# A change to a kernel

A Trainium2 kernel in Tile for eight cores. Each change is traced through the code before it is run; then its result is given, and at the end why.

## The inputs

From the reference program:

~~~python
D_MODEL = 1024
BATCH = 1
SEQ = 1024
DEPTH = 1
MIX_WIDTH = D_MODEL
GDN_WIDTH = MIX_WIDTH // 2
GDN_HEAD_DIM = 64
GDN_HEADS = GDN_WIDTH // GDN_HEAD_DIM
GDN_CHUNK = 64
CONV_K = 5
SGU_WIDTH = MIX_WIDTH - GDN_WIDTH
SGU_GROUPS = 4
SGU_GROUP_DIM = SGU_WIDTH // SGU_GROUPS
SGU_CHUNK = 128
FF_DIM = 4 * D_MODEL
EPS = 1e-6
SPLIT_SIZES = (GDN_WIDTH, GDN_WIDTH, GDN_WIDTH, GDN_WIDTH,
               GDN_HEADS, GDN_HEADS, GDN_HEADS, GDN_HEADS,
               SGU_WIDTH, SGU_WIDTH)
SPLIT_POINTS = tuple(int(s) for s in np.cumsum(SPLIT_SIZES)[:-1])
IN_COLS = sum(SPLIT_SIZES)
kernel_name = "hybrid_gdn_sgu_encoder_block"
_first_inputs = setup_float32
_narrow_inputs = setup_float32
~~~

The reference program's inputs, by name, type and shape, before any split over the cores:

~~~text
x: bfloat16 [1, 1024, 1024]
norm_mix: bfloat16 [1, 1024]
w_in: bfloat16 [1, 1024, 3104]
conv_w: bfloat16 [1, 5, 1536]
a_log_fwd: bfloat16 [1, 8]
dt_bias_fwd: bfloat16 [1, 8]
a_log_bwd: bfloat16 [1, 8]
dt_bias_bwd: bfloat16 [1, 8]
gdn_norm: bfloat16 [1, 64]
sgu_v_norm: bfloat16 [1, 4, 128]
sgu_w: bfloat16 [1, 4, 128, 128]
sgu_b: bfloat16 [1, 4, 128]
sgu_out_norm: bfloat16 [1, 4, 128]
w_out: bfloat16 [1, 1024, 1024]
norm_ffn: bfloat16 [1, 1024]
w_ff1: bfloat16 [1, 1024, 4096]
w_ff2: bfloat16 [1, 4096, 1024]
norm_final: bfloat16 [1024]
~~~

## The kernel

This version passes the check below.

~~~python
from contextlib import ExitStack
import numpy as np
import ml_dtypes
from concourse import bass, mybir
AF = mybir.ActivationFunctionType
ALU = mybir.AluOpType
AX = mybir.AxisListType
BF = mybir.dt.bfloat16
F32 = mybir.dt.float32
EPS = 1e-6
LEVELS = (1, 2, 4, 8, 16, 32)
def input_shard_spec():
    head = (None, ("core_a", "core_b", "hbm"))
    return {
        "a_log_fwd": head,
        "a_log_bwd": head,
        "dt_bias_fwd": head,
        "dt_bias_bwd": head,
    }
def _consts():
    i = np.arange(128)
    same = (i[:, None] // 64) == (i[None, :] // 64)
    gt = i[:, None] > i[None, :]
    lt = i[:, None] < i[None, :]
    eq = i[:, None] == i[None, :]
    pm = (i % 64)[:, None]
    c = np.arange(64)[None, :]
    parts = {
        "ls0": same & gt,
        "ls1": same & lt,
        "ui0": same & (lt | eq),
        "ui1": same & (gt | eq),
        "ones_bd": same,
        "uc0": pm <= c,
        "uc1": pm >= c,
        "mb0": np.where(c >= pm, 0.0, -1000.0),
        "mb1": np.where(c <= pm, 0.0, -1000.0),
        "i64": pm == c,
        "fold32": i[:, None] % 32 == i[None, :] % 32,
    }
    for d in range(2):
        parts["nt%d" % d] = -1.0 * ((pm // 2 == c // 2) & (c % 2 == 1 - d) & (pm % 2 == d))
    for b in LEVELS[1:]:
        for d in range(2):
            cc = np.array([x for x in range(64) if (x // b) % 2 == d])[None, :]
            parts["nm%d_%d" % (b, d)] = -1.0 * ((pm // (2 * b) == cc // (2 * b)) & ((pm // b) % 2 == 1 - d))
    off, cols, at = {}, [], 0
    for k, v in parts.items():
        v = np.asarray(v, dtype=np.float32)
        off[k] = (at, v.shape[1])
        cols.append(v)
        at += v.shape[1]
    early = [eq, i[:, None] == (i[None, :] + 64) % 128, (i[:, None] // 64) == np.arange(2)[None, :]]
    early = np.concatenate([np.asarray(v, dtype=np.float32) for v in early], axis=1)
    return np.concatenate(cols, axis=1).astype(ml_dtypes.bfloat16), off, early.astype(ml_dtypes.bfloat16)
def kernel(tc, ins, outs):
    nc = tc.nc
    carr, coff, iarr = _consts()
    cdram = nc.inline_tensor(carr, name="kconsts")
    idram = nc.inline_tensor(iarr, name="kident")
    x = ins["x"][0]
    w_in = ins["w_in"][0].rearrange("(k p) c -> p k c", p=128)
    ET = mybir.EngineType
    with ExitStack() as es:
        pool = es.enter_context(tc.sbuf_pool(name="sb", bufs=1))
        pp = es.enter_context(tc.psum_pool(name="ps", bufs=8))
        rpool = es.enter_context(tc.sbuf_pool(name="rot", bufs=2))
        wpool = es.enter_context(tc.sbuf_pool(name="wpool", bufs=11))
        es.enter_context(tc.manual_schedule(engines={ET.PE, ET.Activation, ET.DVE, ET.SP}))
        OFF = {"ot0": "ts0", "ot1": "ts1", "ot2": "xs1", "ot3": "xs0", "f64": "E4_0", "f32": "E4_1", "hrb": "E2_0", "y1": "E2_1", "osq": "th0", "sj": "rb", "svr": "th1", "svg": "dr1", "WQ": "cdiag", "QQ": "xdiag", "PT": "wgs", "mixT": "th2", "vnr": "dr0", "gn": "xs0", "gated": "junk", "gsq": "th1", "gated2": "xs1", "junk2": "junk", "hT": "act", "ffT": "u1", "wg": "u1", "xp": "u2", "x2": "u2", "x2b": "tok", "x2l": "xoT", "junk3": "sq", "rh": "xsum", "uw": "uw2"}
        def S(name, shape, dt=BF):
            return pool.tile(shape, dt, name=name, tag=OFF.get(name, name))
        def R(name, shape, dt=BF):
            return rpool.tile(shape, dt, name=name, tag={"rl": "xsq", "rh": "xsum", "MT": "xsq"}.get(name, name))
        def PS(shape, dt=F32, name="ps"):
            return pp.tile(shape, dt, name=name, tag="ps")
        def W(name, shape):
            return wpool.tile(shape, BF, name=name, tag="w")
        V, A, G, T = nc.vector, nc.scalar, nc.gpsimd, nc.tensor
        mm = T.matmul
        wg = S("wg", [128, 8, 256])
        wgate_all = S("wgate_all", [128, 8, 32])
        xT_ = [W("xT%d" % h, [128, 4, 1024]) for h in range(2)]
        def xT(k):
            return xT_[k // 4][:, k % 4, :]
        cst = S("cst", [128, carr.shape[1]])
        ident_t = S("ident", [128, 258])
        ident, swap, oneblk = ident_t[:, 0:128], ident_t[:, 128:256], ident_t[:, 256:258]
        nmr = S("nmr", [8, 128])
        rows = S("rows", [16, 128])
        cwr = S("cwr", [5, 3, 64])
        par = S("par", [128, 4])
        gdn_bc = S("gdn_bc", [128, 64])
        vg_bc = S("vg_bc", [128, 512])
        on_bc = S("on_bc", [128, 512])
        nfin = S("nfin", [128, 256])
        xo = S("xo", [128, 1024])
        sgw = S("sgw", [128, 4, 128])
        w_sv = W("w_sv", [128, 8, 512])
        w_su = W("w_su", [128, 8, 512])
        w_out = [W("wout%d" % h, [128, 4, 1024]) for h in range(2)]
        w1 = [W("w1_%d" % f, [128, 8, 512]) for f in range(8)]
        def C(key):
            a, n = coff[key]
            return cst[:, a:a + n]
        i64 = C("i64")
        for k in range(8):
            nc.sync.dma_start_transpose(out=xT(k), in_=x[:, k * 128:(k + 1) * 128])
        pid_a = nc.scalar.partition_id()
        pid_g = nc.gpsimd.partition_id()
        w_head = w_in[:, :, 0:2048].rearrange("p k (j c) -> p k j c", j=4)[:, :, :, bass.ds(pid_a * 64, 64)]
        for k in range(8):
            nc.scalar.dma_start(out=wg[:, k, :].rearrange("p (j c) -> p j c", j=4), in_=w_head[:, k])
            if k == 0:
                nc.scalar.dma_start(out=nmr[:], in_=ins["norm_mix"][0].rearrange("(k p) -> k p", p=128))
                nc.scalar.dma_start(out=ident_t[:], in_=idram[:, :])
        A.preload_act_table_set("natural_log_exp_and_others")
        zz = S("zz", [128, 512])
        mhalf = S("mhalf", [128, 16], F32)
        G.memset(mhalf[:, 0:8], -0.5)
        G.memset(mhalf[:, 8:16], 0.5)
        V.memset(zz[:], 0.0)
        cw = ins["conv_w"][0]
        G.dma_start(out=cwr[:], in_=cw.rearrange("t (j c) -> t j c", j=3)[:, :, bass.ds(pid_g * 64, 64)])
        G.dma_start(out=wgate_all[:], in_=w_in[:, :, 2048:2080])
        for j, nm in enumerate(("a_log_fwd", "a_log_bwd", "dt_bias_fwd", "dt_bias_bwd")):
            G.dma_start(out=par[:, j:j + 1], in_=ins[nm][0:1, 0:1].to_broadcast([128, 1]))
        pid_s = nc.sync.partition_id()
        nc.sync.dma_start(out=cst[:], in_=cdram[:, :])
        nc.sync.dma_start(out=w_sv[:], in_=w_in[:, :, 2592:3104])
        nc.sync.dma_start(out=w_su[:], in_=w_in[:, :, 2080:2592])
        nc.sync.dma_start(out=xo[:], in_=x[bass.ds(pid_s * 128, 128), :])
        nc.sync.dma_start(out=rows[0:8, :], in_=ins["norm_ffn"][0].rearrange("(k p) -> k p", p=128))
        nc.sync.dma_start(out=rows[8:12, :], in_=ins["sgu_out_norm"][0])
        nc.sync.dma_start(out=rows[12:16, :], in_=ins["sgu_b"][0])
        nc.sync.dma_start(out=sgw[:], in_=ins["sgu_w"][0].rearrange("g t s -> t g s"))
        nc.sync.dma_start(out=gdn_bc[:], in_=ins["gdn_norm"][0:1, :].to_broadcast([128, 64]))
        nc.sync.dma_start(out=vg_bc[:], in_=ins["sgu_v_norm"][0:1].rearrange("a g c -> a (g c)").to_broadcast([128, 512]))
        nc.sync.dma_start(out=on_bc[:], in_=ins["sgu_out_norm"][0:1].rearrange("a g c -> a (g c)").to_broadcast([128, 512]))
        for h in range(2):
            nc.sync.dma_start(out=w_out[h][:], in_=ins["w_out"][0].rearrange("(k p) c -> p k c", p=128)[:, 4 * h:4 * h + 4, :])
        for f in range(8):
            nc.sync.dma_start(out=w1[f][:], in_=ins["w_ff1"][0].rearrange("(k p) c -> p k c", p=128)[:, :, f * 512:(f + 1) * 512])
            if f == 3:
                for n in range(4):
                    nc.sync.dma_start(out=nfin[n * 32:n * 32 + 32, :], in_=ins["norm_final"][n * 256:n * 256 + 256].unsqueeze(0).to_broadcast([32, 256]))
        def bc8(ap, n=64):
            return ap.unsqueeze(1).to_broadcast([128, 8, n])
        def sc64(ap):
            return ap.unsqueeze(2).to_broadcast([128, 8, 64])
        epsb = S("epsb", [128, 1], F32)
        ones1 = S("ones1", [128, 1])
        onesm = S("onesm", [128, 128])
        V.memset(epsb[:], EPS)
        V.memset(ones1[:], 1.0)
        V.memset(onesm[:], 1.0)
        def warm(ps, n):
            for _ in range(n):
                mm(ps[:], lhsT=zz[:, 0:128], rhs=zz[:], start=True, stop=True)
        wps = PS([128, 512], name="warm")
        warm(wps, 6)
        nps = PS([128, 8], name="nps")
        nT = S("nT", [128, 8], F32)
        mm(nps[:], lhsT=nmr[:], rhs=ident[0:8, 0:8], start=True, stop=True)
        V.tensor_copy(nT[:], nps[:])
        warm(wps, 1)
        wgs = S("wgs", [128, 8, 256])
        wgate = S("wgate", [128, 8, 4])
        wgate2 = S("wgate2", [128, 8, 4])
        sgn = S("sgn", [128, 4])
        G.tensor_copy(wgate[:], wgate_all[:].rearrange("p k (g h) -> p k g h", h=8)[:, :, :, bass.ds(pid_g, 1)].rearrange("p k g h -> p k (g h)"))
        V.memset(sgn[:, 0:2], -1.0)
        V.memset(sgn[:, 2:4], 1.0)
        Q_, K_, V_, Z_ = range(4)
        ss_b = PS([128, 8], name="ss")
        gt_b = PS([128, 8, 4], name="gt")
        pj = [PS([128, 512], name="pj%d" % j) for j in range(4)]
        rT = S("rT", [128, 16], F32)
        cwT = S("cwT", [128, 3, 5], F32)
        cdiag = S("cdiag", [128, 3, 5, 128])
        xdiag = S("xdiag", [128, 3, 5, 128])
        xoT = S("xoT", [128, 8, 128])
        swT = S("swT", [128, 4, 128])
        xr = S("xr", [128, 1], F32)
        ea = S("ea", [128, 2], F32)
        junk = S("junk", [128, 1024])
        mm(ss_b[:], lhsT=zz[:, 0:128], rhs=zz[:, 0:8], start=True, stop=False)
        mm(gt_b[:].rearrange("p a b -> p (a b)"), lhsT=zz[:, 0:128], rhs=zz[:, 0:32], start=True, stop=False)
        def gates(k):
            for t in range(8):
                mm(gt_b[:, t, :], lhsT=xT(k)[:, t * 128:(t + 1) * 128], rhs=wgate2[:, k, :], start=False, stop=False, skip_group_check=True)
        def scale_w(k):
            V.tensor_scalar(wgs[:, k, :], wg[:, k, :], nT[:, k:k + 1], None, op0=ALU.mult)
        def sumsq_x(xsum):
            for t in range(8):
                mm(ss_b[:, t:t + 1], lhsT=xsum[:, t * 128:(t + 1) * 128], rhs=ones1[:], start=False, stop=False, skip_group_check=True)
        scale_w(0)
        cps = PS([128, 3, 5], name="cps")
        for k in range(8):
            xsq = R("xsq", [128, 1024])
            V.tensor_mul(xsq[:], xT(k), xT(k))
            if k < 7:
                scale_w(k + 1)
            if k % 4:
                xs = R("xsum", [128, 1024])
                V.tensor_add(xs[:], xsum[:], xsq[:])
                xsum = xs
            else:
                xsum = xsq
            if k == 3:
                xsum0 = xsum
                V.tensor_scalar(cwT[:], cps[:], 0.5, None, op0=ALU.mult)
                V.tensor_mul(wgate2[:], wgate[:], sgn[:].unsqueeze(1).to_broadcast([128, 8, 4]))
                V.tensor_mul(wgate2[:], wgate2[:], nT[:].unsqueeze(2).to_broadcast([128, 8, 4]))
            for j in (K_, V_, Q_, Z_):
                for h in range(2):
                    mm(pj[j][h * 64:h * 64 + 64, :], lhsT=wgs[:, k, j * 64:(j + 1) * 64], rhs=xT(k)[:, h * 512:(h + 1) * 512], start=(k == 0), stop=(k == 7))
            if k == 2:
                for j in range(3):
                    for h in (0, 64):
                        mm(cps[h:h + 64, j, :], lhsT=cwr[:, j, :], rhs=ident[0:5, 0:5], start=True, stop=True)
            if k == 4:
                sumsq_x(xsum0)
            if k == 7:
                sumsq_x(xsum)
                mm(ss_b[:], lhsT=zz[:, 0:128], rhs=zz[:, 0:8], start=False, stop=True)
            for kk in {4: (0, 1, 2), 5: (3, 4), 6: (5,), 7: (6, 7)}.get(k, ()):
                gates(kk)
        def scaled(eng, out, in_, f):
            if eng is A:
                A.mul(out, in_, f)
            else:
                eng.tensor_scalar(out, in_, f, None, op0=ALU.mult)
        def tap_mats(eng, j):
            for t in range(5):
                scaled(eng, cdiag[:, j, t, :], ident, cwT[:, j, t:t + 1])
            for t, lo in ((4, 0), (3, 0), (0, 64), (1, 64)):
                scaled(eng, xdiag[:, j, t, lo:lo + 64], swap[:, lo:lo + 64], cwT[:, j, t:t + 1])
        tap_mats(A, K_)
        tap_mats(A, V_)
        for h in range(2):
            G.tensor_mul(xoT[:, 4 * h:4 * h + 4, :], xT_[h][:, :, bass.ds(pid_g * 128, 128)], nT[:, 4 * h:4 * h + 4].unsqueeze(2).to_broadcast([128, 4, 128]))
        mm(gt_b[:].rearrange("p a b -> p (a b)"), lhsT=zz[:, 0:128], rhs=zz[:, 0:32], start=False, stop=True)
        lnx = S("lnx", [128, 8], F32)
        rstd = S("rstd", [128, 8], F32)
        rstb = S("rstb", [128, 8])
        A.activation(ea[:], par[:, 0:2], AF.Exp)
        A.activation(lnx[:], ss_b[:], AF.Ln, bias=epsb[:], scale=1.0 / 1024)
        A.activation(rstb[:], lnx[:], AF.Exp, scale=-0.5)
        A.activation(rstd[:], lnx[:], AF.Exp, scale=-0.5)
        G.tensor_copy(xr[:], rstd[:, bass.ds(pid_g, 1)])
        svp = PS([128, 512], name="svp")
        def sv_proj(ks):
            for k in ks:
                mm(svp[:], lhsT=xoT[:, k, :], rhs=w_sv[:, k, :], start=(k == 0), stop=(k == 7))
        sv_proj(range(0, 1))
        rb = S("rb", [128, 512])
        rbp = PS([128, 512], name="rbp")
        for t in range(4):
            for h in range(2):
                mm(rbp[h * 64:h * 64 + 64, t * 128:(t + 1) * 128], lhsT=rstb[:, h * 4 + t:h * 4 + t + 1].to_broadcast([128, 64]), rhs=ident, start=True, stop=True)
        A.copy(rb[:], rbp[:])
        sv_proj(range(1, 6))
        gy = S("gy", [128, 8, 4], F32)
        ga = S("ga", [128, 8, 4], F32)
        V.tensor_mul(gy[:], gt_b[:], rstd[:].unsqueeze(2).to_broadcast([128, 8, 4]))
        V.tensor_add(gy[:, :, 2:4], gy[:, :, 2:4], par[:, 2:4].unsqueeze(1).to_broadcast([128, 8, 2]))
        A.activation(ga[:], gy[:], AF.Abs)
        A.activation(ga[:], ga[:], AF.Exp, scale=-1.0)
        A.activation(ga[:], ga[:], AF.Ln, bias=1.0)
        A.preload_act_table_set("exp_and_others")
        xp = S("xp", [128, 4, 516])
        G.memset(xp[:, :, 0:2], 0.0)
        G.memset(xp[:, :, 514:516], 0.0)
        def xpm(j, scale=rb):
            V.tensor_mul(xp[:, j, 2:514], pj[j][:], scale[:])
        xpm(K_)
        sp = S("sp", [128, 8, 4], F32)
        V.scalar_tensor_tensor(sp[:], gy[:], 0.0, ga[:], op0=ALU.max, op1=ALU.add)
        gf = S("gf", [128, 4, 8], F32)
        ghi = S("ghi", [128, 4, 8])
        glo = S("glo", [128, 4, 8])
        for d in range(2):
            V.tensor_scalar(gf[:, d, :], sp[:, :, 2 + d], ea[:, d:d + 1], -1.0, op0=ALU.mult, op1=ALU.mult)
        V.tensor_scalar(gf[:, 2:4, :], sp[:, :, 0:2].rearrange("p t d -> p d t"), -1.0, None, op0=ALU.mult)
        V.tensor_copy(ghi[:], gf[:])
        V.tensor_sub(glo[:], gf[:], ghi[:])
        dr = [S("dr%d" % d, [128, 8, 64]) for d in range(2)]
        V.tensor_mul(dr[0][:], bc8(C("uc0")), sc64(ghi[:, 0, :]))
        V.tensor_mul(dr[1][:], bc8(C("uc1")), sc64(ghi[:, 1, :]))
        tap_mats(G, Q_)
        act = S("act", [128, 4, 512])
        th = [S("th%d" % j, [128, 512 if j else 520], F32)[:, 0:512] for j in range(4)]
        cps2 = {}
        def conv(j, taps=range(5)):
            if 0 in taps:
                cps2[j] = PS([128, 512], name="cp%d" % j)
            cp = cps2[j]
            for t in taps:
                mm(cp[:], lhsT=cdiag[:, j, t, :], rhs=xp[:, j, t:t + 512], start=(t == 0), stop=(t == 4))
            if 4 in taps:
                for (t, n) in ((4, 2), (3, 1)):
                    mm(cp[0:64, 512 - n:512], lhsT=xdiag[:, j, t, 0:64], rhs=xp[:, j, 2:2 + n], start=False, stop=True, skip_group_check=True)
                for (t, n) in ((0, 2), (1, 1)):
                    mm(cp[64:128, 0:n], lhsT=xdiag[:, j, t, 64:128], rhs=xp[:, j, 514 - n:514], start=False, stop=True, skip_group_check=True)
                tanh(j, cp)
        def tanh(j, cp):
            A.activation(th[j], cp[:], AF.Tanh)
        def silu(j, cp):
            V.scalar_tensor_tensor(act[:, j, :], th[j], 1.0, cp[:], op0=ALU.add, op1=ALU.mult)
        ssn = {}
        def sumsq(j):
            ssn[j] = PS([128, 4, 2], name="ssn")
            for t in range(4):
                mm(ssn[j][:, t, :], lhsT=sq[:, j, t * 128:(t + 1) * 128], rhs=oneblk, start=True, stop=True)
        def ss8(j):
            return ssn[j][:].rearrange("p t h -> p h t")
        def v8(ap):
            return ap.rearrange("p (h t) -> p h t", h=2)
        def gram(src):
            dst = [PS([128, 4, 64], name="gram") for _ in range(2)]
            for t in range(4):
                for (h, r) in ((0, 0), (1, 64), (0, 64), (1, 0)):
                    c0 = t * 128 + r
                    mm(dst[h][r:r + 64, t, :], lhsT=act[h * 64:h * 64 + 64, K_, c0:c0 + 64], rhs=act[h * 64:h * 64 + 64, src, c0:c0 + 64], start=True, stop=True)
            return dst
        conv(K_)
        silu(K_, cps2[K_])
        sq = S("sq", [128, 2, 512])
        V.tensor_mul(sq[:, K_], act[:, K_], act[:, K_])
        xpm(V_)
        ecum = S("ecum", [128, 2, 3, 8], F32)
        gam = S("gam", [128, 2, 8, 64])
        beta = S("beta", [128, 2, 8], F32)
        dps = []
        for d in range(2):
            dp = PS([128, 8, 64], name="dp%d" % d)
            mm(dp[:], lhsT=ident, rhs=bc8(C("mb%d" % d)), start=True, stop=False)
            mm(dp[:], lhsT=ident, rhs=sc64(ghi[:, 2 + d, :]), start=False, stop=False)
            mm(dp[:], lhsT=ident, rhs=sc64(glo[:, 2 + d, :]), start=False, stop=False)
            mm(dp[:], lhsT=C("ls%d" % d), rhs=dr[d][:], start=False, stop=True)
            if d == 0:
                sv_proj(range(6, 7))
                gg = gram(K_)
                sv_proj(range(7, 8))
                sumsq(K_)
            A.activation(gam[:, d], dp[:], AF.Exp)
        cum = PS([128, 2, 3, 8], name="cum")
        for d in range(2):
            for n, key in enumerate(("ui%d" % d, "ls%d" % d, "ones_bd")):
                mm(cum[:, d, n, :], lhsT=C(key), rhs=ghi[:, d, :], start=True, stop=False)
                mm(cum[:, d, n, :], lhsT=C(key), rhs=glo[:, d, :], start=False, stop=True)
        A.activation(ecum[:], cum[:], AF.Exp)
        A.activation(beta[:], gf[:, 2:4, :], AF.Exp)
        svr = S("svr", [128, 512], F32)
        A.copy(svr[:], svp[:])
        su = S("su", [128, 4, 128])
        sv = S("sv", [128, 4, 128])
        vss = S("vss", [128, 2, 4], F32)
        vr = S("vr", [128, 2, 4], F32)
        sj = S("sj", [128, 4, 128])
        svg = S("svg", [128, 4, 128])
        vnr = S("vnr", [128, 4, 128])
        gated = S("gated", [128, 4, 128])
        def group_sq(src, n, gs=range(4)):
            for g in gs:
                A.activation(sj[:, g, :], src[:, g, :], AF.Square, scale=float(128 ** -0.5), accum_out=vss[:, n, g:g + 1])
        rk = S("rk", [128, 8], F32)
        ske = S("ske", [128, 8], F32)
        V.tensor_scalar(v8(ske[:]), ss8(K_), EPS, None, op0=ALU.add)
        V.reciprocal(rk[:], ske[:])
        kn = S("kn", [128, 8], F32)
        G1 = S("G1", [128, 8, 64])
        gnt = S("gnt", [128, 2, 8, 64])
        E1T = [S("E1T%d" % d, [128, 8, 64]) for d in range(2)]
        MT = [R("MT", [128, 8, 128]) for d in range(2)]
        for d in range(2):
            for h in range(2):
                G.memset(MT[d][h * 64:h * 64 + 64, :, 64 - h * 64:128 - h * 64], 0.0)
        V.tensor_mul(gnt[:, 0], gam[:, 0], bc8(C("nt0")))
        for h in range(2):
            V.tensor_mul(G1[:, 4 * h:4 * h + 4], gg[h][:], rk[:, 4 * h:4 * h + 4].unsqueeze(2).to_broadcast([128, 4, 64]))
        V.tensor_mul(E1T[0][:], gnt[:, 0], G1[:])
        V.tensor_mul(gnt[:, 1], gam[:, 1], bc8(C("nt1")))
        V.tensor_mul(E1T[1][:], gnt[:, 1], G1[:])
        lam = S("lam", [128, 2, 8], F32)
        def do_MT(d):
            for h in range(2):
                V.tensor_mul(MT[d][h * 64:h * 64 + 64, :, h * 64:h * 64 + 64], gam[h * 64:h * 64 + 64, d], G1[h * 64:h * 64 + 64])
        tok = S("tok", [128, 4, 8, 64])
        def totok(eng, j):
            tp = PS([128, 4, 128], BF, name="tp")
            for t in range(4):
                T.transpose(tp[:, t, :], act[:, j, t * 128:(t + 1) * 128], ident)
            src = tp[:].rearrange("p t (h c) -> p t h c", h=2)
            dst = tok[:, j].rearrange("p (h t) c -> p t h c", h=2)
            (eng.tensor_copy if eng is V else eng.copy)(dst, src)
        quads = [(p, r) for p in range(8) for r in (0, 64)]
        Xs = [S("xs%d" % d, [128, 8, 64]) for d in range(2)]
        Ts = [S("ts%d" % d, [128, 8, 64]) for d in range(2)]
        E = {}
        for d in range(2):
            G.tensor_copy(Xs[d][:], bc8(i64))
            G.tensor_copy(Ts[d][:], bc8(i64))
        for b in LEVELS[1:]:
            for d in range(2):
                E[b, d] = S("E%d_%d" % (b, d), [128, 8, 64])
                G.memset(E[b, d][:], 0.0)
        kqs = S("kqs", [128, 8, 64])
        q_tok, z_tok, k_tok, v_tok = tok[:, Q_], tok[:, Z_], tok[:, K_], tok[:, V_]
        XP = [PS([128, 8, 64], name="XP%d" % d) for d in range(2)]
        TP = [PS([128, 8, 64], name="TP%d" % d) for d in range(2)]
        for d in range(2):
            mm(XP[d][:], lhsT=ident, rhs=bc8(i64), start=True, stop=True)
            mm(TP[d][:], lhsT=ident, rhs=bc8(i64), start=True, stop=True)
        def do_silu(j):
            silu(j, cps2[j])
        def do_z1():
            A.activation(th[Z_], xp[:, Z_, 2:514], AF.Tanh, scale=0.5)
        def do_z2():
            V.scalar_tensor_tensor(act[:, Z_], th[Z_], 1.0, xp[:, Z_, 2:514], op0=ALU.add, op1=ALU.mult)
        def group_rstd(n):
            G.tensor_scalar(vr[:, n, :], vss[:, n, :], EPS, None, op0=ALU.add)
            G.tensor_tensor(vr[:, n, :], vr[:, n, :], mhalf[:, 0:4], op=ALU.pow)
        def do_svg():
            A.activation(sv[:].rearrange("p a b -> p (a b)"), svr[:], AF.Gelu, scale=xr[:])
        def do_lam():
            V.tensor_mul(lam[:], beta[:], rk[:].unsqueeze(1).to_broadcast([128, 2, 8]))
            G.tensor_mul(dl[:], ecum[:, :, 1, :], lam[:])
        def do_sv():
            group_sq(sv, 0)
            group_rstd(0)
            G.tensor_mul(svg[:].rearrange("p a b -> p (a b)"), sv[:].rearrange("p a b -> p (a b)"), vg_bc[:])
            G.tensor_mul(vnr[:], svg[:], vr[:, 0, :].unsqueeze(2).to_broadcast([128, 4, 128]))
        def do_su():
            A.activation(su[:].rearrange("p a b -> p (a b)"), sup[0][:], AF.Gelu, scale=xr[:])
        def do_swt():
            tps = PS([128, 4, 128], BF, name="tps")
            for g in range(4):
                T.transpose(tps[:, g, :], sgw[:, g, :], ident)
            V.tensor_copy(swT[:], tps[:])
        def gram_q():
            kq = gram(Q_)
            for h in range(2):
                V.tensor_mul(kqs[:, 4 * h:4 * h + 4], kq[h][:], rk[:, 4 * h:4 * h + 4].unsqueeze(2).to_broadcast([128, 4, 64]))
        vk = S("vk", [128, 8, 3, 64])
        kg, vn = [vk[:, :, 0], vk[:, :, 2]], vk[:, :, 1]
        nec = S("nec", [128, 2, 8], F32)
        dl = S("dl", [128, 2, 8], F32)
        kd = [S("kd%d" % d, [128, 8, 64]) for d in range(2)]
        dq = [S("dq%d" % d, [128, 8, 64]) for d in range(2)]
        dg = [S("dg%d" % d, [128, 8, 64]) for d in range(2)]
        atT = S("atT", [128, 2, 8, 64])
        zg = S("zg", [128, 8, 64])
        G.tensor_scalar(nec[:], ecum[:, :, 0, :], -1.0, None, op0=ALU.mult)
        G.tensor_tensor(kn[:], ske[:], mhalf[:, 8:16], op=ALU.pow)
        G.tensor_scalar(gdn_bc[:], gdn_bc[:], 4.0, None, op0=ALU.mult)
        for d in range(2):
            G.tensor_mul(dg[d][:], bc8(i64), sc64(ecum[:, d, 2, :]))
            G.tensor_mul(dq[d][:], bc8(i64), sc64(ecum[:, d, 0, :]))
        def operands1():
            for d in range(2):
                G.tensor_mul(kg[d], k_tok, sc64(nec[:, d, :]))
            for d in range(2):
                G.tensor_mul(kd[d][:], k_tok, sc64(dl[:, d, :]))
        def do_mixed():
            sup.append(PS([128, 4, 128], name="mp"))
            mp = sup[1]
            mm(mp[:], lhsT=rows[:], rhs=ident[0:16, 12:16].unsqueeze(2).to_broadcast([16, 4, 128]), start=True, stop=False)
            for g in range(4):
                mm(mp[:, g, :], lhsT=swT[:, g, :], rhs=vnr[:, g, :], start=False, stop=(g == 3))
        def do_gated(h):
            V.tensor_mul(gated[:, 2 * h:2 * h + 2], sup[1][:, 2 * h:2 * h + 2], su[:, 2 * h:2 * h + 2])
        opl = []
        def idle(n):
            if not opl:
                opl.append(PS([128, 8, 64], name="op"))
            for _ in range(n):
                mm(opl[0][:].rearrange("p a b -> p (a b)"), lhsT=zz[:, 0:128], rhs=zz[:], start=True, stop=True)
        def do_vn():
            V.tensor_mul(vn, v_tok, sc64(kn[:]))
        def operands2():
            for d in range(2):
                G.tensor_mul(atT[:, d], gam[:, d], kqs[:])
            G.tensor_mul(sq[:, Q_], act[:, Q_], act[:, Q_])
            G.tensor_mul(zg[:], z_tok, bc8(gdn_bc[:]))
        def load_gelu():
            A.preload_act_table_set("gelu_and_others")
        def half(ap, b, which):
            return ap.rearrange("p (g two b) -> p g two b", two=2, b=b)[:, :, which, :]
        def half8(ap, b, which):
            return ap.rearrange("p t (g two b) -> p (t g) two b", two=2, b=b)[:, :, which, :]
        def sgu_proj(dst, w, ks):
            for k in ks:
                mm(dst[:], lhsT=xoT[:, k, :], rhs=w[:, k, :], start=(k == 0), stop=(k == 7))
        def level1():
            b = 1
            for d in range(2):
                for (p, r) in quads:
                    mm(XP[d][r:r + 64, p, :], lhsT=E1T[d][r:r + 64, p, :], rhs=i64[r:r + 64, :], start=False, stop=True, skip_group_check=True)
                mm(TP[d][:], lhsT=ident, rhs=E1T[d][:], start=False, stop=True, skip_group_check=True)
                A.copy(half8(Xs[d][:], b, d), half8(XP[d][:], b, d))
                do_MT(d)
                if d == 0:
                    A.copy(half8(Ts[d][:], b, 1 - d), half8(TP[d][:], b, 1 - d))
                else:
                    V.tensor_copy(half8(Ts[d][:], b, 1 - d), half8(TP[d][:], b, 1 - d))
            yield
            yield
        def level(b):
            last = b == LEVELS[-1]
            mx = []
            for d in range(2):
                ps = PS([128, 8, 32], name="mx%d" % d)
                for p in range(8):
                    mm(ps[:, p, :], lhsT=MT[d][:, p, :], rhs=half(Xs[d][:, p, :], b, d), start=True, stop=True)
                mx.append(ps)
            for d in range(2):
                V.tensor_mul(E[b, d][:].rearrange("p t (g two b) -> p t g two b", two=2, b=b)[:, :, :, d, :],
                             mx[d][:].rearrange("p t (g b) -> p t g b", b=b),
                             C("nm%d_%d" % (b, d)).rearrange("p (g b) -> p g b", b=b).unsqueeze(1).to_broadcast([128, 8, 32 // b, b]))
            yield
            for d in range(2):
                if not last:
                    for (p, r) in quads:
                        mm(half(XP[d][r:r + 64, p, :], b, d), lhsT=Ts[d][r:r + 64, p, :], rhs=half(E[b, d][r:r + 64, p, :], b, d), start=False, stop=True, skip_group_check=True)
                for (p, r) in quads:
                    mm(half(TP[d][r:r + 64, p, :], b, 1 - d), lhsT=E[b, d][r:r + 64, p, :], rhs=half(Ts[d][r:r + 64, p, :], b, 1 - d), start=False, stop=True, skip_group_check=True)
                if not last:
                    A.copy(half8(Xs[d][:], b, d), half8(XP[d][:], b, d))
                if d == 0:
                    A.copy(half8(Ts[d][:], b, 1 - d), half8(TP[d][:], b, 1 - d))
                else:
                    V.tensor_copy(half8(Ts[d][:], b, 1 - d), half8(TP[d][:], b, 1 - d))
            yield
        fill = {
            1: ([lambda: conv(V_, (0,)), do_lam, lambda: totok(V, K_), load_gelu], [operands1]),
            2: ([lambda: conv(V_, (1, 2)), lambda: xpm(Z_)], [do_svg, do_z1, lambda: xpm(Q_)]),
            4: ([lambda: conv(V_, (3, 4)), do_z2], []),
            8: ([lambda: do_silu(V_), lambda: conv(Q_, (0, 1))], [do_sv]),
            16: ([lambda: totok(A, V_), do_vn, lambda: conv(Q_, (2,))], []),
            32: ([lambda: conv(Q_, (3, 4))], [lambda: do_silu(Q_), lambda: totok(A, Z_), do_swt]),
        }
        sup = []
        def su_proj(a, b):
            if a == 0:
                sup.append(PS([128, 512], name="sup"))
            sgu_proj(sup[0], w_su, range(a, b))
        for b in LEVELS:
            g = level1() if b == 1 else level(b)
            for part in range(2):
                next(g)
                for fn in fill[b][part]:
                    fn()
        uw = S("uw", [128, 2, 8, 128])
        for d in range(2):
            for hh in range(2):
                ps = PS([128, 4, 128])
                for p4 in range(4):
                    p = hh * 4 + p4
                    for r in (0, 64):
                        mm(ps[r:r + 64, p4, :], lhsT=Ts[d][r:r + 64, p, :], rhs=vk[r:r + 64, p, d:d + 2, :].rearrange("p a b -> p (a b)"), start=True, stop=True)
                if hh == 0:
                    V.tensor_copy(uw[:, d, 0:4, :], ps[:])
                else:
                    A.copy(uw[:, d, 4:8, :], ps[:])
        gram_q()
        totok(A, Q_)
        su_proj(0, 2)
        operands2()
        gn = S("gn", [128, 4, 128])
        mixT = S("mixT", [128, 8, 128])
        rps = PS([128, 16], name="rps")
        mm(rps[:], lhsT=rows[:], rhs=ident[0:16, 0:16], start=True, stop=True)
        V.tensor_copy(rT[:], rps[:])
        def U(d, p, r):
            return uw[r:r + 64, d, p, 64 - 64 * d:128 - 64 * d]
        def NW(d, p, r):
            return uw[r:r + 64, d, p, 64 * d:64 * d + 64]
        PT = S("PT", [128, 2, 8, 64])
        PN = S("PN", [128, 8, 64])
        QQ = S("QQ", [128, 2, 8, 64])
        WQ = S("WQ", [128, 2, 8, 64])
        p1 = []
        for h in range(2):
            ps, r = PS([128, 8, 64], name="p1"), h * 64
            for d in range(2):
                mm(ps[d * 64:d * 64 + 64], lhsT=i64[r:r + 64, :], rhs=dg[d][r:r + 64], start=True, stop=True)
            for p in range(8):
                for d in range(2):
                    mm(ps[d * 64:d * 64 + 64, p, :], lhsT=NW(d, p, r), rhs=kd[d][r:r + 64, p, :], start=False, stop=True, skip_group_check=True)
            if h == 0:
                V.tensor_copy(PT[:, h], ps[:])
            else:
                A.copy(PT[:, h], ps[:])
        pn = PS([128, 8, 64], name="pn")
        for d in range(2):
            r = d * 64
            mm(pn[r:r + 64], lhsT=i64[r:r + 64, :], rhs=dg[d][r:r + 64], start=True, stop=True)
        for p in range(8):
            for d in range(2):
                r = d * 64
                mm(pn[r:r + 64, p, :], lhsT=kd[d][r:r + 64, p, :], rhs=NW(d, p, r), start=False, stop=True, skip_group_check=True)
        V.tensor_copy(PN[:], pn[:])
        for h in range(2):
            ps, r = PS([128, 8, 64], name="p2"), h * 64
            for p in range(8):
                for d in range(2):
                    mm(ps[d * 64:d * 64 + 64, p, :], lhsT=kd[d][r:r + 64, p, :], rhs=U(d, p, r), start=True, stop=True)
            if h == 0:
                A.copy(QQ[:, h], ps[:])
            else:
                V.tensor_copy(QQ[:, h], ps[:])
        p3 = [PS([128, 8, 64], name="p3") for _ in range(2)]
        def wq(h):
            r = h * 64
            for p in range(8):
                for d in range(2):
                    mm(p3[h][d * 64:d * 64 + 64, p, :], lhsT=q_tok[r:r + 64, p, :], rhs=dq[d][r:r + 64, p, :], start=True, stop=False)
                for d in range(2):
                    mm(p3[h][d * 64:d * 64 + 64, p, :], lhsT=NW(d, p, r), rhs=atT[r:r + 64, d, p, :], start=False, stop=True)
            A.copy(WQ[:, h], p3[h][:])
        P2 = S("P2", [128, 8, 64])
        Q2 = S("Q2", [128, 8, 64])
        su_proj(2, 8)
        do_su()
        w2 = [W("w2_%d" % f, [128, 4, 1024]) for f in range(8)]
        def load_w2(f):
            nc.sync.dma_start(out=w2[f][:], in_=ins["w_ff2"][0].rearrange("(k p) c -> p k c", p=128)[:, 4 * f:4 * f + 4, :])
        load_w2(0)
        b1, b2 = PS([128, 8, 64], name="b1"), PS([128, 8, 64], name="b2")
        for p in range(8):
            for d in range(2):
                o, e = d * 64, 1 - d
                mm(b1[o:o + 64, p, :], lhsT=PN[o:o + 64, p, :], rhs=PT[o:o + 64, e, p, :], start=True, stop=True)
        for d in range(2):
            o, e = d * 64, 1 - d
            mm(b2[o:o + 64], lhsT=i64[o:o + 64, :], rhs=QQ[o:o + 64, e], start=True, stop=True)
        for p in range(8):
            for d in range(2):
                o, e = d * 64, 1 - d
                mm(b2[o:o + 64, p, :], lhsT=PT[o:o + 64, e, p, :], rhs=QQ[o:o + 64, d, p, :], start=False, stop=True, skip_group_check=True)
        A.copy(P2[:], b1[:])
        ST = S("ST", [128, 8, 64])
        G.memset(ST[0:64, 0, :], 0.0)
        G.memset(ST[64:128, 7, :], 0.0)
        osq = S("osq", [128, 8, 65], F32)
        ms = S("ms", [128, 8], F32)
        V.tensor_copy(ST[0:64, 1, :], b2[0:64, 0, :])
        V.tensor_copy(ST[64:128, 6, :], b2[64:128, 7, :])
        A.copy(Q2[:], b2[:])
        do_mixed()
        def scan(s):
            pf, pb = s, 7 - s
            ps = PS([128, 64], name="scan")
            mm(ps[0:64, :], lhsT=P2[0:64, pf, :], rhs=ST[0:64, pf, :], start=True, stop=True)
            mm(ps[64:128, :], lhsT=P2[64:128, pb, :], rhs=ST[64:128, pb, :], start=True, stop=True)
            V.tensor_add(ST[0:64, pf + 1, :], ps[0:64, :], Q2[0:64, pf, :])
            V.tensor_add(ST[64:128, pb - 1, :], ps[64:128, :], Q2[64:128, pb, :])
        xw = [PS([128, 512], name="xw") for _ in range(2)]
        def xw_res(n):
            mm(xw[n][:], lhsT=ident, rhs=xo[:, n * 512:(n + 1) * 512], start=True, stop=False)
        def xw_sgu(n):
            for c in range(4):
                mm(xw[n][:], lhsT=mixT[:, 4 + c, :], rhs=w_out[1][:, c, n * 512:(n + 1) * 512], start=False, stop=False)
        def o_intra(ps_):
            for p in ps_:
                for d in range(2):
                    for r in (0, 64):
                        mm(op[r:r + 64, p, :], lhsT=atT[r:r + 64, d, p, :], rhs=U(d, p, r), start=False, stop=True, skip_group_check=True)
        idle(1)
        op = opl[0]
        gsq = S("gsq", [128, 4, 128], F32)
        gated2 = S("gated2", [128, 4, 128])
        do_gated(0)
        scan(1)
        do_gated(1)
        for h in range(2):
            G.tensor_mul(gsq[:, 2 * h:2 * h + 2], gated[:, 2 * h:2 * h + 2], gated[:, 2 * h:2 * h + 2])
        wq(0)
        scan(2)
        wq(1)
        V.tensor_reduce(vss[:, 1, 0:2], gsq[:, 0:2], axis=AX.X, op=ALU.add)
        A.preload_act_table_set("natural_log_exp_and_others")
        o_intra(range(4))
        scan(3)
        V.tensor_reduce(vss[:, 1, 2:4], gsq[:, 2:4], axis=AX.X, op=ALU.add)
        G.tensor_scalar(vss[:, 1, :], vss[:, 1, :], 1.0 / 128, None, op0=ALU.mult)
        group_rstd(1)
        o_intra(range(4, 8))
        scan(4)
        V.tensor_mul(gated2[:].rearrange("p a b -> p (a b)"), gated[:].rearrange("p a b -> p (a b)"), on_bc[:])
        w2p = PS([128, 8, 64], name="w2p")
        for p in range(8):
            for d in range(2):
                o, e = d * 64, 1 - d
                mm(w2p[o:o + 64, p, :], lhsT=PN[o:o + 64, p, :], rhs=WQ[o:o + 64, e, p, :], start=True, stop=True)
        scan(5)
        for d in range(2):
            o, e = d * 64, 1 - d
            for p in range(8):
                mm(op[e * 64:e * 64 + 64, p, :], lhsT=WQ[o:o + 64, e, p, :], rhs=QQ[o:o + 64, d, p, :], start=False, stop=True, skip_group_check=True)
        A.copy(WQ[0:64, 1], w2p[0:64])
        A.copy(WQ[64:128, 0], w2p[64:128])
        scan(6)
        sumsq(Q_)
        V.tensor_scalar(osq[:, :, 64:65].rearrange("p (h t) o -> p h (t o)", h=2), ss8(Q_), EPS, 4096 * EPS, op0=ALU.add, op1=ALU.mult)
        xw_res(0)
        V.tensor_mul(gn[:], ident.unsqueeze(1).to_broadcast([128, 4, 128]), vr[:, 1, :].unsqueeze(2).to_broadcast([128, 4, 128]))
        for p in range(8):
            for h in range(2):
                mm(op[h * 64:h * 64 + 64, p, :], lhsT=WQ[:, h, p, :], rhs=ST[:, p, :], start=False, stop=True, skip_group_check=True)
        tpg = PS([128, 4, 128], name="tpg")
        for g in range(4):
            mm(tpg[:, g, :], lhsT=gated2[:, g, :], rhs=gn[:, g, :], start=True, stop=True)
        xw_res(1)
        osb = S("osb", [128, 8, 64])
        for h in range(2):
            A.activation(osq[:, 4 * h:4 * h + 4, 0:64], op[:, 4 * h:4 * h + 4, :], AF.Square)
            V.tensor_reduce(ms[:, 4 * h:4 * h + 4], osq[:, 4 * h:4 * h + 4, :], axis=AX.X, op=ALU.add)
        fl = S("fl", [128, 8])
        y1 = S("y1", [128, 8, 64])
        y = S("y", [128, 8, 64])
        A.copy(mixT[:, 4:8, :], tpg[:])
        A.activation(ms[:], ms[:], AF.Ln)
        A.activation(fl[:], ms[:], AF.Exp, scale=-0.5)
        xw_sgu(0)
        xw_sgu(1)
        V.tensor_mul(y1[:], op[:], zg[:])
        V.tensor_mul(y[:], y1[:], sc64(fl[:]))
        yt = S("yt", [128, 8, 64])
        with tc.collective(replica_groups=[list(range(8))], shared_outs=[yt[:]], sems=1) as cc:
            (recv,) = cc.sems
            inc = cc.remote_dma_broadcast_einops(yt[:], y[:], remote_sem=recv, rearrange="R p S f -> S p R f")
            cc.wait_inc(recv, inc, acquire=[yt[:]])
        tpy = PS([128, 4, 128], BF, name="tpy")
        for c in range(4):
            T.transpose(tpy[:, c, :], yt[:, 2 * c:2 * c + 2, :].rearrange("p a b -> p (a b)"), ident)
        V.tensor_copy(mixT[:, 0:4, :], tpy[:])
        for f in range(1, 8):
            G.tensor_copy(w2[f][0:1, 0, 0:1], yt[0:1, 0, 0:1])
            load_w2(f)
        x2b = S("x2b", [128, 1024])
        x2l = S("x2l", [128, 1024])
        hT = S("hT", [128, 8, 128])
        for n in range(2):
            for c in range(4):
                mm(xw[n][:], lhsT=mixT[:, c, :], rhs=w_out[0][:, c, n * 512:(n + 1) * 512], start=False, stop=(c == 3))
            A.copy(x2b[:, n * 512:(n + 1) * 512], xw[n][:])
        ff1 = [PS([128, 4, 128], name="ff1")]
        mm(ff1[0][:], lhsT=zz[:, 0:128], rhs=zz[:], start=True, stop=True)
        def h_part(t):
            tph = PS([128, 2, 128], BF, name="tph")
            for k in range(2):
                T.transpose(tph[:, k, :], x2b[:, (2 * t + k) * 128:(2 * t + k + 1) * 128], ident)
            if t != 2:
                V.tensor_mul(hT[:, 2 * t:2 * t + 2, :], tph[:], rT[:, 2 * t:2 * t + 2].unsqueeze(2).to_broadcast([128, 2, 128]))
            else:
                for k in range(2):
                    A.mul(hT[:, 2 * t + k, :], tph[:, k, :], rT[:, 2 * t + k:2 * t + k + 1])
        for half_ in range(2):
            h_part(2 * half_)
            h_part(2 * half_ + 1)
            for j in range(4):
                for k in range(4 * half_, 4 * half_ + 4):
                    mm(ff1[0][:, j, :], lhsT=w1[0][:, k, j * 128:(j + 1) * 128], rhs=hT[:, k, :], start=False, stop=True, skip_group_check=True)
        x2s = S("x2s", [128, 3], F32)
        junk2 = S("junk2", [128, 1024])
        hr = S("hr", [128, 1], F32)
        for n in range(2):
            A.activation(junk2[:, n * 512:(n + 1) * 512], xw[n][:], AF.Square, accum_out=x2s[:, n:n + 1])
            V.tensor_sub(x2l[:, n * 512:(n + 1) * 512], xw[n][:], x2b[:, n * 512:(n + 1) * 512])
        V.tensor_add(x2s[:, 2:3], x2s[:, 0:1], x2s[:, 1:2])
        A.activation(hr[:], x2s[:, 2:3], AF.Ln, scale=1.0 / 1024, bias=epsb[:])
        hrb16 = S("hrb16", [128, 2])
        hrb = S("hrb", [128, 128], F32)
        A.activation(hr[:], hr[:], AF.Exp, scale=-0.5)
        ffT = S("ffT", [128, 32, 128])
        rls = []
        def relu_sq(f4):
            rh = R("rh", [128, 4, 128])
            V.tensor_mul(rh[:], rls[f4][:], hrb[:].unsqueeze(1).to_broadcast([128, 4, 128]))
            V.tensor_mul(ffT[:, f4 * 4:f4 * 4 + 4, :], rh[:], rh[:])
        for f4 in range(8):
            ps = ff1[0] if f4 == 0 else PS([128, 4, 128], name="ff1")
            for j in range(4 if f4 else 0):
                for k in range(8):
                    mm(ps[:, j, :], lhsT=w1[f4][:, k, j * 128:(j + 1) * 128], rhs=hT[:, k, :], start=(k == 0), stop=(k == 7))
            rl = R("rl", [128, 4, 128])
            rls.append(rl)
            A.activation(rl[:], ps[:], AF.Relu)
            if f4 == 1:
                V.tensor_copy(hrb16[:, 0:1], hr[:])
                V.tensor_sub(hrb16[:, 1:2], hr[:], hrb16[:, 0:1])
                hps = PS([128, 128], name="hps")
                for n in range(2):
                    mm(hps[:], lhsT=hrb16[:, n:n + 1].to_broadcast([128, 128]), rhs=ident, start=(n == 0), stop=(n == 1))
                V.tensor_copy(hrb[:], hps[:])
                relu_sq(0)
            if f4 >= 1:
                relu_sq(f4)
        groups = ((0, 32), (32, 32), (64, 32), (96, 32))
        oall = [W("oall%d" % i, [128, 8, 512]) for i in range(2)]
        obs = [oall[i // 2][:, :, i % 2 * 256:i % 2 * 256 + 256] for i in range(4)]
        fold = S("f32", [128, 128], F32)
        G.tensor_copy(fold[:], C("fold32"))
        junk3 = S("junk3", [128, 512])
        with tc.collective(replica_groups=[list(range(8))], shared_outs=[oall[0][:], oall[1][:]], sems=4) as cc:
            parts = []
            def finish(gi):
                t0, m = groups[gi]
                nb = 128 // m
                cw_ = 1024 // nb
                ys = parts[gi]
                gs = S("gs%d" % gi, [128, 1], F32)
                fr = S("fr%d" % gi, [128, 1], F32)
                ot = S("ot%d" % gi, [128, cw_])
                A.activation(junk3[:, 0:cw_], ys[:], AF.Square, accum_out=gs[:])
                fps = PS([128, 1], name="fold")
                mm(fps[:], lhsT=fold[:], rhs=gs[:], start=True, stop=True)
                A.activation(fr[:], fps[:], AF.Ln, scale=1.0 / 1024, bias=epsb[:])
                A.activation(fr[:], fr[:], AF.Exp, scale=-0.5)
                V.scalar_tensor_tensor(ot[:], ys[:], fr[:, 0:1], nfin[:], op0=ALU.mult, op1=ALU.mult)
                inc = cc.remote_dma_broadcast_einops(obs[gi], ot[:], remote_sem=cc.sems[gi], repeat="R p f -> S p R f")
                cc.wait_inc(cc.sems[gi], inc, acquire=[obs[gi]])
                for n in range(nb):
                    nc.sync.dma_start(out=outs[0][0].rearrange("(r p) d -> p r d", p=128)[t0:t0 + m, :, n * cw_:(n + 1) * cw_], in_=obs[gi][n * m:(n + 1) * m])
            for gi, (t0, m) in enumerate(groups):
                nb = 128 // m
                cw_ = 1024 // nb
                ys = PS([128, cw_], name="ys%d" % gi)
                for si, src in enumerate((x2b, x2l)):
                    for n in range(nb):
                        mm(ys[n * m:(n + 1) * m, :], lhsT=ident[:, t0:t0 + m], rhs=src[:, n * cw_:(n + 1) * cw_], start=(si == 0), stop=False)
                for f in range(32):
                    if f == 40 // nb and gi:
                        finish(gi - 1)
                    for n in range(nb):
                        mm(ys[n * m:(n + 1) * m, :], lhsT=ffT[:, f, t0:t0 + m], rhs=w2[f // 4][:, f % 4, n * cw_:(n + 1) * cw_], start=False, stop=(f == 31))
                parts.append(ys)
            finish(3)
~~~

## The check

Each version is built for the chip and then run in the instruction-level simulator with its race detector on. The run must end, and the outputs must be finite and agree with the reference within bounds. A version can fail by a data race, a semaphore race, a deadlock, NaN or inf, wrong values, a read of memory that it has not written, or a refusal by the build. The simulator fills memory that was never written with NaN and refuses most reads of bytes that still belong to an earlier tile. Tile gives a tile its slot at its first write; tiles of one tag take their slots in the order in which the code first writes them, while other ready work may be reordered; a deadlock over slots is found when the kernel is built.

## Change 1, to the kernel above

~~~diff
--- before.py
+++ after.py
@@ -534,11 +534,11 @@
                     V.tensor_copy(half8(Ts[d][:], b, 1 - d), half8(TP[d][:], b, 1 - d))
             yield
         fill = {
-            1: ([lambda: conv(V_, (0,)), do_lam, lambda: totok(V, K_), load_gelu], [operands1]),
-            2: ([lambda: conv(V_, (1, 2)), lambda: xpm(Z_)], [do_svg, do_z1, lambda: xpm(Q_)]),
-            4: ([lambda: conv(V_, (3, 4)), do_z2], []),
-            8: ([lambda: do_silu(V_), lambda: conv(Q_, (0, 1))], [do_sv]),
-            16: ([lambda: totok(A, V_), do_vn, lambda: conv(Q_, (2,))], []),
+            1: ([lambda: totok(A, K_)], [operands1]),
+            2: ([do_lam, lambda: xpm(Z_)], [lambda: conv(V_, (0, 1, 2)), do_z1, lambda: xpm(Q_)]),
+            4: ([lambda: conv(V_, (3, 4)), do_z2], [load_gelu]),
+            8: ([lambda: do_silu(V_), lambda: conv(Q_, (0, 1))], [do_svg]),
+            16: ([lambda: totok(A, V_), do_vn, lambda: conv(Q_, (2,))], [do_sv]),
             32: ([lambda: conv(Q_, (3, 4))], [lambda: do_silu(Q_), lambda: totok(A, Z_), do_swt]),
         }
         sup = []
@@ -627,7 +627,6 @@
         w2 = [W("w2_%d" % f, [128, 4, 1024]) for f in range(8)]
         def load_w2(f):
             nc.sync.dma_start(out=w2[f][:], in_=ins["w_ff2"][0].rearrange("(k p) c -> p k c", p=128)[:, 4 * f:4 * f + 4, :])
-        load_w2(0)
         b1, b2 = PS([128, 8, 64], name="b1"), PS([128, 8, 64], name="b2")
         for p in range(8):
             for d in range(2):
@@ -726,6 +725,9 @@
         A.activation(fl[:], ms[:], AF.Exp, scale=-0.5)
         xw_sgu(0)
         xw_sgu(1)
+        ff1 = [PS([128, 4, 128], name="ff1")]
+        for _ in range(4):
+            mm(ff1[0][:].rearrange("p a b -> p (a b)"), lhsT=zz[:, 0:128], rhs=zz[:], start=True, stop=True)
         V.tensor_mul(y1[:], op[:], zg[:])
         V.tensor_mul(y[:], y1[:], sc64(fl[:]))
         yt = S("yt", [128, 8, 64])
@@ -737,7 +739,7 @@
         for c in range(4):
             T.transpose(tpy[:, c, :], yt[:, 2 * c:2 * c + 2, :].rearrange("p a b -> p (a b)"), ident)
         V.tensor_copy(mixT[:, 0:4, :], tpy[:])
-        for f in range(1, 8):
+        for f in range(8):
             G.tensor_copy(w2[f][0:1, 0, 0:1], yt[0:1, 0, 0:1])
             load_w2(f)
         x2b = S("x2b", [128, 1024])
@@ -747,8 +749,6 @@
             for c in range(4):
                 mm(xw[n][:], lhsT=mixT[:, c, :], rhs=w_out[0][:, c, n * 512:(n + 1) * 512], start=False, stop=(c == 3))
             A.copy(x2b[:, n * 512:(n + 1) * 512], xw[n][:])
-        ff1 = [PS([128, 4, 128], name="ff1")]
-        mm(ff1[0][:], lhsT=zz[:, 0:128], rhs=zz[:], start=True, stop=True)
         def h_part(t):
             tph = PS([128, 2, 128], BF, name="tph")
             for k in range(2):
~~~

### Trace

1. Hunks in order.
 - `fill[1]`: drops `conv(V_, (0,))`, `do_lam` and `load_gelu` from part 0. `totok(V, K_)` becomes `totok(A, K_)`. Part 1 stays `[operands1]`. Touches `lam`, `dl`, `tok`, a PSUM tile `tp`.
 - `fill[2]`: part 0 becomes `do_lam, xpm(Z_)`; part 1 becomes `conv(V_, (0, 1, 2)), do_z1, xpm(Q_)`. Touches PSUM tile `cp2`, `xp`, `th`.
 - `fill[4]`, `[8]`, `[16]`: `load_gelu` to level 4 part 1, `do_svg` to level 8 part 1, `do_sv` to level 16 part 1.
 - `load_w2(0)` removed after `do_su()`; the later loop becomes `range(8)` with a Pool copy into each `w2[f]`. Touches tag "w", 11 slots.
 - `ff1` and four clearing matmuls move before `y1`; the old single clear goes. Touches tag "ps", 8 banks.

2. `totok(A, K_)`. `(eng.tensor_copy if eng is V else eng.copy)(dst, src)` picks `nc.scalar.copy`, which reads PSUM `tp` (bf16) and writes SBUF `tok`. The PSUM page allows ScalarE reads of any dtype there, and `totok(A, V_)` has the same operand shapes. The tile is complete before `operands1` reads `k_tok`, since part 0 is traced before part 1. Legal.

3. `do_lam`'s move. Its lines are `V.tensor_mul(lam[:], beta[:], ...)` and `G.tensor_mul(dl[:], ecum[:, :, 1, :], lam[:])`. Who reads `dl`? `operands1` does: `G.tensor_mul(kd[d][:], k_tok, sc64(dl[:, d, :]))`. The question is whether the writer still precedes this reader.
 The driver runs `for b in LEVELS`, then `for part in range(2): next(g); for fn in fill[b][part]: fn()`. By hand after the change:
 - b=1, part 0: level1's matmuls and copies, then `totok(A, K_)`.
 - b=1, part 1: the second `yield`, then `operands1`. It writes `kg[0]`, `kg[1]`, then `kd[0]` from `dl[:, 0, :]` and `kd[1]` from `dl[:, 1, :]`.
 - b=2, part 0: the `mx` matmuls and `E[2, d]`, then `do_lam` writes `lam` and `dl`.
 - b=32 is the last trip; nothing there touches `dl`.
 So the read at level 1 comes ahead of the write at level 2.

4. Could another writer fill `dl` earlier? `dl = S("dl", [128, 2, 8], F32)` creates it; `OFF` has no entry "dl", so its tag is its own name, and no entry of `OFF` maps another tile to "dl". The set-up lines between it and the loop write `nec`, `kn`, `gdn_bc`, `dg`, `dq`, with no memset of `dl`. The only write is in `do_lam`.

5. Could the scheduler put the write first? Dependencies follow the traced accesses: a read traced before a write gives a write-after-read edge, holding `do_lam`'s write behind `operands1`. Pool is not in `manual_schedule`, but reordering ready work does not cross that edge. So `kd` has no producer for its scale: the tile has 2×8 fp32 values per partition, all unwritten at the read, on every schedule. This is a read of memory never written.

6. Downstream, for the kind of symptom: `kd` feeds `PT`, `PN` and `QQ`, so NaN fill would reach `P2`, the scan and the output if the read itself were let through. The read comes first.

7. `conv(V_, (0, 1, 2))` at level 2 part 1. Does it still find its input and a bank? `xpm(V_)` was traced long before, so `xp[:, V_]` is written. Banks then: XP×2, TP×2, and `cp2` is the fifth; each later level through 16 adds two `mx` tiles, making seven, and `totok` an eighth at level 16, where `cp2` has already been drained by `do_silu(V_)` at level 8. `conv(Q_, ...)` takes its place in the count. Eight suffice.

8. `do_svg` at level 8 and `do_sv` at level 16. `svr` sits under tag "th1" and is read only in `do_svg`; the next holder, `gsq`, is written after the levels. `sj` shares "rb", whose last read is `xpm(Q_)` at level 2. `svg` and `vnr` follow the `dr` tiles, last read by the `dp` matmuls. `vnr` is written at level 16, before `do_mixed`. `load_gelu` comes at level 4, ahead of the Gelu. These close.

9. `w2` slots. First writers of tag "w": xT 2, `w_sv`, `w_su`, `w_out` 2, `w1_0..4` make 11. `w1_5..7` take xT0, xT1, `w_sv` slots; `w2_0` follows `w_su`'s release after `su_proj(2, 8)`. Now its first write is the Pool copy from `yt`, still before `w2_1`'s, so the tag order is unchanged. The DMA overwrites the marker element and is ordered behind it by the write-after-write. `w2_7` waits for `w1_4`, whose readers need `hT` and nothing from Pool's copies into `w2`. No cycle.

10. `ff1` earlier. Four `start=True` matmuls of `zz` write zero over one bank; by the PSUM page of the Trainium skill a start matmul overwrites and sets the written bits, so the later `start=False` adds land on zero. Live banks then: `op`, `xw` ×2, `tpg` until its copy, `ff1`; `tpy` still fits. `ff1` is defined before every use.

11. Weighing. The slot, bank and table moves close. The reordering of `do_lam` behind `operands1` does not: `dl` is read at level 1 and first written at level 2, with certainty. The forecast is a failure by reading unwritten memory; NaN in outputs or a build complaint about a tile without a slot are weaker second readings.

Verdict before the run: it reads memory that it has not written, or goes out of bounds (chance of passing: 3 in 100).

### Result

The version read memory that it had not written, or went out of bounds.

~~~text
concourse.bass_interp.WorkerFailure: Worker process crashed during simulation: 1 (exit code 1), 2 (exit code 1), 3 (exit code 1), 4 (exit code 1), 5 (exit code 1), 6 (exit code 1), 7 (exit code 1), 8 (exit code 1)
Worker 1 raised RuntimeError: Attempt to read data for sbuf tensor dl_659 (id: 125) accessed memory that's uninitialized
(The other workers' errors are in this exception's `raised`, and on stderr.)
~~~

## Trying a fix

Steps 3 to 5 found this fault: `dl_659` in the message is the tile `dl`, which `operands1` reads at level 1 while `do_lam` writes it at level 2. The repair moves only `do_lam`, back ahead of that reader.

~~~diff
--- before.py
+++ after.py
@@ -535,6 +535,6 @@
             yield
         fill = {
-            1: ([lambda: totok(A, K_)], [operands1]),
-            2: ([do_lam, lambda: xpm(Z_)], [lambda: conv(V_, (0, 1, 2)), do_z1, lambda: xpm(Q_)]),
+            1: ([lambda: totok(A, K_), do_lam], [operands1]),
+            2: ([lambda: xpm(Z_)], [lambda: conv(V_, (0, 1, 2)), do_z1, lambda: xpm(Q_)]),
             4: ([lambda: conv(V_, (3, 4)), do_z2], [load_gelu]),
             8: ([lambda: do_silu(V_), lambda: conv(Q_, (0, 1))], [do_svg]),
~~~

`beta`, `rk` and `ecum` are written before the level loop, so `do_lam` can fill `lam` and `dl` in part 0, and `operands1` reads `dl` in part 1. No tile or bank is added. At level 2, `XP`, `TP`, the two projections still held and two `mx` tiles make eight banks, and `conv(V_, ...)` opens after both `mx` tiles are read. The remaining risk is a second fault in the moved `w2_0` load or the early `ff1`, which looks small. Chance of passing: 90 in 100.

The patched version passed the check.

The run confirms the repair, which moves one callback over two lines of the table, together with the rest of the change; it tests no other hunk alone, and the patched version was not run on a chip. The patch cures the fault: `dl` now holds values when `kd` is scaled. It gives up the later place of `do_lam`, whose Vector multiply is again issued at level 1. Part 1 of level 1, ahead of `operands1`, would serve as well.

## Why change 1 failed

Tile takes its dependencies from the accesses in the order in which the code issues them. A read issued ahead of a tile's only write gets no edge from a writer, and no schedule can supply the value. This rests on the code's order, and the runs bear it out. In the passing kernel `do_lam` stood in `fill[1]` part 0, ahead of `operands1` in part 1; that position protected the read.

A chip would be harmed too: `kd` would be scaled by whatever the 64 bytes per partition of `dl` held, and `kd` feeds `PT`, `PN` and `QQ`. The chip outcome was not run.

The trace in hindsight. Step 3 decided it, with step 4 closing other writers.

Step 7 is false in "`cp2` is the fifth": it leaves out `pj[Q_]`, which `xpm(Q_)` reads only after `conv(V_, (0, 1, 2))` in the same part, so `cp2` is the sixth. At level 2 part 0 the two `mx` tiles also stand beside `XP`, `TP`, `pj[Z_]` and `pj[Q_]`, which makes eight. Its counts for the later levels and its conclusion that eight suffice still hold, and the patched version, which leaves these banks as they were, was built and passed.

The failing run agrees with step 6: the read was refused before any NaN spread. The alternatives in step 11 did not occur.

To carry over. When callbacks are moved between entries of a staged schedule table, list for each moved one the tiles it writes, and check that every reader of those values is still issued after it, in a later entry or further on in the same entry.
